# A change to a kernel

A Trainium2 kernel in raw Bass. Each change is traced through the code before it is run; then its result is given, and at the end why.

## The inputs

From the reference program:

~~~python
D_MODEL = 1024
BATCH = 1
SEQ = 1024
DEPTH = 2
DEC_BATCH = 8
DEC_SEQ = 1
PAST_LEN = 1024
PAGE_SIZE = 128
N_A_LAYERS = DEPTH // 2
N_B_LAYERS = DEPTH - N_A_LAYERS
D_RNN = D_MODEL
LRU_HEADS = 8
LRU_BLOCK = D_RNN // LRU_HEADS
LRU_CONV_W = 4
LRU_C = 8.0
N_HEADS = 16
HEAD_DIM = 64
N_KV_HEADS = 4
GROUP = N_HEADS // N_KV_HEADS
Q_WIDTH = N_HEADS * HEAD_DIM
L_CMP = 32
D_CMP = 16
CMP_HIDDEN = 128
L_SEL = 64
TOP_N = 8
WINDOW = 512
Q_BLOCK = 128
ROT_DIM = HEAD_DIM // 4
ROPE_THETA = 500000.0
N_KV_SLOTS = 4
D_FF = 3 * D_MODEL
FFN_CONV_W = 3
N_MOD = 6
EPS = 1e-6
NEG_INF = -1e30
FORCED_SCORE = 1e6
kernel_name = 'hawk_nsa_yoco_decode_step'
~~~

The reference program's inputs, by name, type and shape:

~~~text
x_prompt: float32 [1, 1024, 1024]
x_sample: float32 [8, 1, 1024]
c_prompt: float32 [1, 1024]
c_sample: float32 [8, 1024]
cache_nsa_kv: float32 [80, 128, 4, 4, 64]
page_table: int32 [8, 8]
state_nsa_win: float32 [8, 512, 2, 4, 64]
state_lru_h: float32 [1, 8, 1024]
state_lru_conv: float32 [1, 8, 3, 1024]
state_ffn_conv: float32 [2, 8, 2, 6144]
w_mod: float32 [2, 1024, 6144]
b_mod: float32 [2, 6144]
g_norm: float32 [2, 4, 1024]
w_lru_in: float32 [1, 1024, 2048]
b_lru_in: float32 [1, 2048]
w_lru_conv: float32 [1, 4, 1024]
b_lru_conv: float32 [1, 1024]
w_lru_gate: float32 [1, 2, 8, 128, 128]
b_lru_gate: float32 [1, 2, 1024]
lru_lambda: float32 [1, 1024]
w_lru_out: float32 [1, 1024, 1024]
g_kv: float32 [1024]
w_mod_kv: float32 [1024, 2048]
b_mod_kv: float32 [2048]
w_kv: float32 [1024, 1536]
pe_cmp: float32 [2, 32, 64]
w_cmp1: float32 [2, 2048, 128]
b_cmp1: float32 [2, 128]
w_cmp2: float32 [2, 128, 64]
w_nsa_qg: float32 [1, 1024, 1072]
w_nsa_out: float32 [1, 1024, 1024]
w_ffn_in: float32 [2, 1024, 6144]
w_ffn_conv: float32 [2, 3, 6144]
b_ffn_conv: float32 [2, 6144]
w_ffn_out: float32 [2, 3072, 1024]
~~~

## The kernel

This version passes the check below. Parts that the changes do not touch are left out, as marked.

~~~python
import numpy as np
import concourse.bass as bass
from concourse import mybir
F32 = mybir.dt.float32
F32R = mybir.dt.float32r
I32 = mybir.dt.int32
ALU = mybir.AluOpType
ACT = mybir.ActivationFunctionType
AXX = mybir.AxisListType.X
ds = bass.ds
P = 128
D = 1024
KT = D // P
NPR = 1024
NS = 8
TOK = NPR + NS
NCH = 3
# ... lines 18 to 36 left out
_names = [("b_mod", 112), ("g_norm", 72), ("b_lru_in", 16), ("w_lru_conv", 32), ("b_lru_conv", 8),
          ("b_lru_gate", 16), ("lam", 8), ("w_ffn_conv", 288), ("b_ffn_conv", 96), ("b_cmp1", 2)]
# ... lines 39 to 64 left out
def build(nc, a, o):
# ... lines 66 to 78 left out
    w_raw = [sb(f"w_raw{i}", [P, 1024]) for i in range(2)]
# ... lines 80 to 90 left out
    ts = sb("ts", [P, KT, NS])
# ... lines 92 to 102 left out
    sp2 = sb("sp2", [P, KT], offset=spots["v_new"] + 1536)
    sp2n = sb("sp2n", [P, KT], offset=spots["v_new"] + 1568)
    lhalf = sb("lhalf", [P, 1], offset=spots["v_new"] + 1600)
    rst = sb("rst", [P, KT + 1], offset=spots["v_new"] + 1664)
    assert at[0] <= 229368, at[0]
    def view(name, region, shape, dt=F32, at_byte=0):
        assert at_byte + 4 * int(np.prod(shape[1:])) <= REG * 5
        return sb(name, shape, dt, offset=reg[region] + at_byte)
    def pack(names, region):
        out, off = {}, 0
        for n, shape, dt in names:
            out[n] = view(n, region, shape, dt, off)
# ... lines 115 to 117 left out
    X = view("X", 4, [P, KT, TOK])
    HA = [view("hA_hi", 1, [P, KT, TOK], F32R), view("hA_lo", 2, [P, KT, TOK], F32R)]
    SS = [view("s_hi", 0, [P, KT, TOK], F32R), view("s_lo", 3, [P, KT, TOK], F32R)]
    HB = [view("hB_hi", 2, [P, KT, WIDE], F32R), view("hB_lo", 3, [P, KT, WIDE], F32R)]
    OS = [view("o_lo", 2, [P, KT, TOK], F32R), view("o_hi", 3, [P, KT, TOK], F32R)]
    XQ = view("xq", 4, [P, KT * TOK + 16])
    QR = XQ[:, 0:KT * TOK].rearrange("p (k t) -> p k t", t=TOK)
    Y = view("gelu_y", 3, [P, KT, TOK])
    O1 = view("O1", 1, [P, KT, TOK])
    O0 = view("O0", 0, [P, KT, TOK])
    G = [view("g_hi", 1, [P, PAIRS, TOK], F32R), view("g_lo", 1, [P, PAIRS, TOK], F32R, REG // 2)]
    mw = [view("mw_a", 2, [P, 4, 1024], F32, 16512), view("mw_b", 1, [P, 4, 1024], F32, 16512), None,
          view("mw_c", 3, [P, 4, 1024], F32, 16384)]
# ... lines 131 to 136 stand in the diff
    WX = [(view(f"wx_hi{r}", r, [P, 1024], F32R, 16640), view(f"wx_lo{r}", r, [P, 1024], F32R, 20736)) for r in range(2)]
    W2 = (view("w2_hi", 0, [P, 1024], F32R, 24832), view("w2_lo", 0, [P, 1024], F32R, 28928))
    F = pack([("ua", [P, WIDE + 2], F32), ("ub", [P, WIDE + 2], F32), ("wsum", [P, 48], F32), ("bq", [P, 2], F32), ("za", [P, TOK], F32), ("zb", [P, TOK], F32),
              ("gel", [P, TOK], F32), ("g32", [P, TOK], F32), ("fst", [P, 48, 2, NS], F32),
# ... lines 141 to 145 left out
    def kvbuf(name, shape, dt, off):
        return view(name, 0, shape, dt, off)
# ... lines 148 to 164 left out
    mt2 = [view("mt2_even", 3, [P, 2, NPR]), view("mt2_odd", 3, [P, 2, NPR], F32, 8192)]
# ... lines 166 to 169 left out
    q_keep = view("q_keep", 3, [P, 4, NS], F32, 33024)
# ... lines 171 to 179 left out
    OC = view("oc", 2, [P, KT, TOK])
    vall = view("vall", 0, [P, NS, PAGES, 256])
    sbuf_s = [view(f"pages{i}", 3 + i, [P, PAGES, 768]) for i in range(2)]
    skw = [view(f"kwin{i}", 3 + i, [P, 2, 512], F32, 24576) for i in range(2)]
    vwin = view("vwin", 3, [P, NS, 4, 256])
    pT = view("pT", 4, [P, 13, P])
    pnT = view("pnT", 4, [NS, 2, P], F32, 13 * 512)
    s_s = view("s_s", 4, [P, 1025], F32, 28672)
    wo_raw = view("wo_raw", 4, [P, 1024], F32, 8192)
    WO = (view("wo_hi", 4, [P, 1024], F32R, 12288), view("wo_lo", 4, [P, 1024], F32R, 16384))
# ... lines 190 to 214 left out
    both = nc.alloc_psum_tensor("PCD", [P, 2, 512], F32).ap()
    PC, PD = both[:, 0, :], both[:, 1, :]
    PS = [PA, PB]
    S = {}
    def sem(n):
        if n not in S:
            S[n] = nc.alloc_semaphore(n)
        return S[n]
# ... lines 223 to 244 left out
    def ffn_mod(pe, c, p):
        n = c * PAIRS + (p + 12)
        pe.wait_ge(sem("md_ev"), n)
        rows_of(pe, n * 16 + 16, PC)
# ... lines 249 to 254 left out
    def row_out(act, p, bank, rows=mr):
        act.wait_ge(sem("md_rows"), p + 1)
        after(act, sem("md_fold"), p)
        act.activation(rows, bank[:, 0:P], ACT.Copy).then_inc(sem("md_ev"), 1)
# ... lines 259 to 273 left out
    def mod_load(sp, p, tiles=mt):
# ... lines 275 to 296 left out
    ACC = {1: 2, 3: 2, 5: 0, 7: 2}
    Y_POOL, Y_DVE = (0, 1, 3, 4, 6), (2, 5, 7)
    Y_AT = {k: 26 + i for i, k in enumerate((0, 1, 3, 2, 4, 6, 5, 7))}
    Y_ROW = [NB[2][f"{n}_2"] for n in ("h0", "h1", "sq0", "t1", "sq1")]
# ... lines 301 to 307 stand in the diff
    def sq_of(n, k):
        r = ACC[n]
        return NB[r][f"sq{k % 2}_{r}"] if k else NB[r][f"t0_{r}"]
    THIRDS = [slice(i * CH, (i + 1) * CH) for i in range(NCH)]
# ... lines 312 to 320 left out
    def acc_add(dve, n, k):
        dve.wait_ge(sem("nsq_ready"), 10 * (n // 2) + k + 1)
        dve.drain()
        acc = sq_of(n, 0)
        dve.tensor_tensor(acc, acc, sq_of(n, k), ALU.add).then_inc(sem("acc_added"), 1)
    def acc_thirds(dve, n):
        acc, sq = sq_of(n, 0), sq_of(n, KT - 1)
        dve.drain()
        for i in range(NCH):
            dve.wait_ge(sem("nsq_ready"), 10 * (n // 2) + KT + i)
            dve.tensor_tensor(acc[:, THIRDS[i]], acc[:, THIRDS[i]], sq[:, THIRDS[i]], ALU.add).then_inc(sem("acc_added"), 1)
    def next_tiles(n):
        return {1: (T_FFN0, 24, 0), 3: (T_KV, 120, 1), 5: (T_FFN1, 149, 0)}[n]
    def first_hi(act, n):
# ... lines 335 to 337 left out
        act.activation(w_hi[(t + 1) % 2], w_raw[(t + 1) % 2], ACT.Copy).then_inc(sem("first_hi"), 1)
        act.wait_ge(sem(f"w_in{t % 2}"), 16 * ((t + 2) // 2 + 1))
        act.activation(WX[r][0], w_raw[t % 2], ACT.Copy).then_inc(sem("first_hi"), 1)
    def first_lo(dve, n, i):
# ... lines 342 to 344 left out
        dve.wait_ge(sem("w_split"), t + i)
        dve.tensor_tensor(lo, w_raw[(t + i) % 2], hi.bitcast(F32), ALU.subtract).then_inc(sem("w_split"), 1)
    def warm(pe, bank, products):
        for _ in range(products):
            pe.matmul(bank[:, 0:P], ident, ident, start=True, stop=True, skip_group_check=True)
    def stats(pe, n, evicted):
        warm(pe, PC, {1: 5, 3: 10, 5: 5, 7: 6}[n])
        pe.wait_ge(*evicted)
        acc = sq_of(n, 0)
        cols = PB[:, 2, 2 * P:2 * P + KT + 1] if n == 7 else PA[:, 0, 0:KT + 1]
        for i, cs in enumerate(((0, 1), (2, 3, 4), (5, 6, 7, 8))):
            pe.wait_ge(sem("acc_added"), 9 * (n // 2) + 7 + i)
            for c in cs:
                t = min(c * P, TOK - P)
                mm = pe.matmul(cols[:, c:c + 1], acc[:, t:t + P], ones[:, 0:1], start=True, stop=True, skip_group_check=True)
        mm.then_inc(sem("col_sums"), 1)
        pe.wait_ge(sem("rst_ready"), n)
        if n < 7:
# ... lines 363 to 370 left out
            warm(pe, PA[:, 1, :], 16)
# ... lines 372 to 379 left out
    def ffn_act(act, l):
        E0, D0, t0 = FFN_EV[l], FFN_DONE[l], (T_FFN0, T_FFN1)[l]
        act.wait_ge(sem("x_spill"), (64, 192)[l])
        def pair(c, p, mod):
            n = c * PAIRS + (p + FT * l)
            for b, u in enumerate(("ua", "ub")):
# ... lines 386 to 392 left out
                act.activation(c3(F[u][:, 2:2 + WIDE]), PS[(D0 + b) % 2][:, :, 0:CW], ACT.Copy).then_inc(sem("ev_act"), 1)
            if mod:
                row_out(act, c * PAIRS + (p + 12), PC)
            act.wait_ge(sem("conv_done"), n * 2 + 1)
            act.activation(F["gel"], F["za"], ACT.Gelu_apprx_tanh).then_inc(sem("gelu_ready"), 1)
        def first_sums():
            for n in range(KT):
                act.wait_ge(sem("tile_done"), D0 + 10 + n + 1)
                act.activation(c3(O0[:, n, :]), PS[(D0 + n) % 2][:, :, 0:CH], ACT.Copy).then_inc(sem("sum_out"), 1)
# ... lines 402 to 410 left out
    def ffn_dve(dve, l):
        t0 = (T_FFN0, T_FFN1)[l]
        D0 = FFN_DONE[l]
        dve.wait_ge(sem("x_spill"), (64, 192)[l])
# ... lines 415 to 466 left out
        def gated(c, p, n):
# ... lines 468 to 473 left out
            dve.tensor_tensor(G[1][:, p, :], F["g32"], G[0][:, p, :].bitcast(F32), ALU.subtract).then_inc(sem("g_ready"), 1)
        def last_gated(p, n, f):
            dve.wait_ge(sem("gelu_ready"), n + 1)
            for i in range(NCH):
# ... lines 478 to 488 left out
                dve.tensor_tensor(G[1][:, p, cs], F["g32"][:, cs], G[0][:, p, cs].bitcast(F32),
                                  ALU.subtract).then_inc(sem("g_third" if i < NCH - 1 else "g_ready"), 1)
# ... lines 491 to 534 left out
    def ffn_pe(pe, tile, norm_tiles, l):
# ... lines 536 to 544 left out
        def up(c, p, w, ws=None):
            for b in range(2):
                pe.wait_ge(sem("w_split"), w + b + 1)
# ... lines 548 to 552 left out
        def down(c, w, last_chunk=False):
            if last_chunk:
                pe.wait_ge(sem("w_split"), w + 1)
# ... lines 556 to 575 left out
            for d in range(1 if last_chunk else 0, 4):
                pe.wait_ge(sem("w_split"), w + d + 1)
# ... lines 578 to 620 left out
    def kv_act(act):
# ... lines 622 to 627 left out
        for n in range(12):
# ... lines 629 to 636 left out
            act.activation(c3(kb[n % 2]), PS[n % 2][:, :, 0:CW], ACT.Copy).then_inc(sem("ev_act"), 1)
# ... lines 638 to 647 left out
    def kv_pe(pe, tile, norm_tiles, first_tiles):
# ... lines 649 to 665 left out
        for n in range(2, 12):
            pe.wait_ge(sem("w_split"), T_KV + n + 1)
# ... lines 668 to 743 left out
    def edge_hi(dve, shift):
        dve.tensor_copy(HB[0][:, :, NPR:TOK], ts)
        dve.tensor_copy(HB[0][:, :, WIDE - 3:WIDE], mrows(shift)[:, :, 0:3])
        dve.tensor_copy(HB[0][:, :, TOK:TOK + NC], mrows(shift)).then_inc(sem("edge_hi"), 1)
        dve.drain()
    def edge_lo(dve, shift):
        dve.tensor_tensor(HB[1][:, :, NPR:TOK], ts, HB[0][:, :, NPR:TOK].bitcast(F32), ALU.subtract)
        dve.tensor_copy(HB[1][:, :, WIDE - 3:WIDE], mrows(shift)[:, :, 0:3])
        dve.tensor_tensor(HB[1][:, :, TOK:TOK + NC], mrows(shift), HB[0][:, :, TOK:TOK + NC].bitcast(F32),
                          ALU.subtract).then_inc(sem("edge_lo"), 1)
        dve.drain()
    def lo_row(dve, hn, scale, k):
        dve.wait_ge(sem("hi_done"), 8 * hn + k + 1)
        dve.scalar_tensor_tensor(HB[1][:, k, 0:NPR], X[:, k, 0:NPR], mcol(scale, k), HB[0][:, k, 0:NPR].bitcast(F32),
                                 ALU.mult, ALU.subtract).then_inc(sem("h_ready"), 1)
    def lo_rows(dve, hn, n, scale):
        turned = PC[:, 256:512].rearrange("p (h q x) -> p h q x", h=2, q=4)[:, :, :, 0]
        for k in range(KT):
            lo_row(dve, hn, scale, k)
            if k == 3:
                dve.wait_ge(sem("rms_spread2"), n - 1)
                dve.reciprocal(rst[:, 0:KT].rearrange("p (q h) -> p h q", h=2), turned)
                dve.reciprocal(rms[:, NPR:TOK], rms[:, NPR:TOK]).then_inc(sem("rms_inverted"), 1)
# ... lines 767 to 777 left out
    def norm_act(act, n, x_done, scale):
        r = NREG[n]
        root = NB[r][f"t0_{r}"][:, 0:256]
        for k in range(KT):
            act.wait_ge(sem("x_ready"), x_done + k + 1)
# ... lines 783 to 791 left out
        act.activation(rms[:, 512:1024], PD, ACT.Copy).then_inc(sem("rms_out"), 1)
    Q_EV, Q_DONE = 84, 132
    def q_pe(pe, tile):
        for n in range(2, 9):
            pe.wait_ge(sem("w_split"), T_Q + n + 1)
# ... lines 797 to 805 left out
    def q_act(act):
        act.wait_ge(sem("x_spill"), 128)
        for n in range(9):
            act.wait_ge(sem("tile_done"), Q_DONE + n + 1)
            after(act, sem("q_scaled"), n)
            act.activation(c3(q_rows(n)), PS[n % 2][:, :, 0:CW], ACT.Copy).then_inc(sem("ev_act"), 1)
# ... lines 812 to 816 left out
        act.activation(flat(C["ct"])[:, 0:2 * P], PC[:, 0:2 * P], ACT.Copy).then_inc(sem("cmp_hidden"), 1)
    def q_dve(dve):
# ... lines 819 to 829 left out
        dve.tensor_copy(ts, QR[:, :, NPR:TOK]).then_inc(sem("ts_kept"), 1)
# ... lines 831 to 921 left out
    def stage_c_act(act):
# ... lines 923 to 931 left out
        def exps(u):
            sc = blocks(pbuf[u % 2][:, 0:512], u % QT)
            act.wait_ge(sem("cs_ready"), u + 1)
            act.activation(sc, sc, ACT.Exp, scale=SCALE).then_inc(sem("ce_ready"), 1)
        exps(0)
        for u in range(16):
# ... lines 938 to 942 left out
            act.activation(flat(C["ct"]), PB[:, u % 2, :], ACT.Copy).then_inc(sem("ct_ready"), 1)
            row_out(act, 32 + u, PA[:, 2, :], mr2)
            act.wait_ge(sem("oc_mm"), u + 1)
            act.activation(OC[:, t * 4:t * 4 + 4, i * P:(i + 1) * P], PCD[u % 2].rearrange("p (r n) -> p r n", n=P),
                           ACT.Copy).then_inc(sem("oc_done"), 1)
# ... lines 948 to 980 left out
    def stage_c_dve(dve):
# ... lines 982 to 998 left out
        def lowered(u):
# ... lines 1000 to 1002 left out
            dve.tensor_tensor(blocks(pbuf[u % 2][:, 0:512], i), blocks(PA[:, u % 2, :], i), bn(C["cm"], i),
                              ALU.subtract).then_inc(sem("cs_ready"), 1)
# ... lines 1005 to 1206 left out
    def att_act(act):
        def copy_out(g):
# ... lines 1209 to 1211 left out
            act.activation(to, of, ACT.Copy).then_inc(sem("pt_ready"), 1)
# ... lines 1213 to 1226 left out
    def att_dve(dve):
# ... lines 1228 to 1255 left out
        for s in range(NG + LAG + 2):
            for u in range(NU):
                if UNIT_END[u] == s - 2:
                    dve.wait_ge(sem("exp_done"), 2 * (u + 1))
                    dve.reciprocal(psm[:, u % 16, :], psm[:, u % 16, :]).then_inc(sem("sum_inverted"), 1)
# ... lines 1261 to 1390 left out
    def out_first(pe):
        whi, wlo = WO
        def terms(k, c):
# ... lines 1394 to 1397 left out
        pe.wait_ge(sem("w_split"), T_O + 1)
# ... lines 1399 to 1412 left out
    def smp_act(act):
        def keys_out(q):
            act.wait_ge(sem("page_used"), 2 * q + 2)
            for c in range(2):
                p = 32 * turned(q, c)
                act.activation(s_s[32 * q:32 * q + 32, c * 512:(c + 1) * 512], PA[p:p + 32, c, :], ACT.Copy).then_inc(sem("keys_out"), 1)
# ... lines 1419 to 1429 left out
        for n, (buf, w) in enumerate(((s_c, 63), (s_w, 513), (s_s, 1025))):
            if n == 2:
                act.wait_ge(sem("sT_done"), 1)
                act.activation(pT[:, 8:12, :].rearrange("p k n -> p (k n)"), PC, ACT.Copy)
                act.activation(pnT[:, 1, :], PB[0:NS, 1, P:2 * P], ACT.Copy).then_inc(sem("pT_early"), 1)
                act.wait_ge(sem("sT_done"), 2)
                act.activation(pT[0:64, 12, :], PD[0:64, 0:P], ACT.Copy).then_inc(sem("pT_early"), 1)
# ... lines 1437 to 1440 left out
        act.activation(pT[:, 0:4, :].rearrange("p k n -> p (k n)"), PA[:, 0, :], ACT.Copy).then_inc(sem("pT_half"), 1)
        act.wait_ge(sem("vwin_used"), 1)
        for k in range(KT):
            act.activation(OS[1][:, k, 0:NPR], OC[:, k, 0:NPR], ACT.Copy).then_inc(sem("o_hi"), 1)
        act.wait_ge(sem("so_copied"), 1)
        act.activation(OS[1][:, :, NPR:TOK], OC[:, :, NPR:TOK], ACT.Copy).then_inc(sem("o_hi"), 1)
    def smp_dve(dve):
# ... lines 1448 to 1450 left out
        for b in range(2):
            for par in range(2):
                for t in range(2):
                    for half in range(2):
                        hs = slice(64 * half, 64 * half + 64)
                        c0 = 16 * par + 8 * t + 4 * half
                        rows4 = ts[hs, 4 * t:4 * t + 4, par:NS:2] if b == 0 else \
# ... lines 1458 to 1460 left out
        for s in range(NS):
            dve.wait_ge(sem("skc_done"), s + 1)
            dve.tensor_copy(kcs, PC[:, 0:126].rearrange("p (t n) -> p t n", n=63))
# ... lines 1464 to 1470 left out
        def normalised(n, buf, w, gate):
            dve.wait_ge(sem("sexp_done"), n + 1)
            dve.reciprocal(ssum[:, n:n + 1], ssum[:, n:n + 1])
# ... lines 1474 to 1522 left out
        def low(k, cols):
# ... lines 1524 to 1526 left out
            dve.tensor_tensor(dst, src, hi.bitcast(F32), ALU.subtract).then_inc(sem("o_ready"), 1)
# ... lines 1528 to 1536 left out
        rows4 = PC.rearrange("p (a t s x) -> p a t s x", a=2, t=2, s=2)
# ... lines 1538 to 1583 left out
    def _(sp):
# ... lines 1585 to 1589 left out
        def tile_load(t, b):
            after(sp, sem("w_split"), t - 1)
            src = a["w"][t] if isinstance(t, int) else a["w"][ds(t, 1)].rearrange("o p n -> (o p) n")
            sp.dma_start(w_raw[b], src).then_inc(sem(f"w_in{b}"), 16)
# ... lines 1594 to 1636 left out
        def spill(x_done):
            for k in range(0, KT, 2):
                sp.wait_ge(sem("x_ready"), x_done - KT + k + 2)
                sp.dma_start(x_dram[:, k * TOK:(k + 2) * TOK],
# ... lines 1641 to 1648 stand in the diff
            sp.dma_start(F["fst"].rearrange("p a b c -> p (a b c)"), a[f"fst{l}"]).then_inc(sem("st_in"), 16)
            if l == 0:
                for p in range(1, PAIRS):
                    if p == 3:
# ... lines 1653 to 1670 left out
        spill(16)
# ... lines 1672 to 1706 left out
        sp.wait_ge(sem("x_ready"), 24 + 1)
# ... lines 1708 to 1711 left out
                sp.wait_ge(sem("x_ready"), Y_AT[k])
# ... lines 1713 to 1720 left out
    def _(pool):
        def split(t, b, landed, done, into=None, raw=None):
            hi, lo = into or (w_hi[b], w_lo[b])
            raw = w_raw[b] if raw is None else raw
            pool.wait_ge(sem(f"w_in{b}"), landed)
            after(pool, sem("tile_done"), done)
            pool.tensor_tensor(hi, raw, zero.broadcast_to([P, 1024]), ALU.add)
            pool.drain()
            pool.tensor_tensor(lo, raw, hi.bitcast(F32), ALU.subtract).then_inc(sem("w_split"), 1)
        def first_splits(t0, n, d0):
            for i in (0, *range(3, n)):
                if i == 3:
                    pool.wait_ge(sem("w_split"), t0 + 3)
                done = d0 + (-1, 0, 0, 2, 1)[i] if i < 5 else d0 + i - 1
                split(None, (t0 + i) % 2, 16 * ((t0 + i) // 2 + 1), done)
        def splits(t0, n, d0):
            rolled(pool, 0, n // 2, lambda i: [split(None, (t0 + c) % 2, i * 16 + 16 * ((t0 + c) // 2 + 1),
                                                     i * 2 + (d0 + c - 1)) for c in range(2)])
            if n % 2:
                split(None, (t0 + n - 1) % 2, 16 * ((t0 + n - 1) // 2 + 1), d0 + n - 2)
        def ffn_splits(t0, d0):
            first_splits(t0, 8, d0)
            done = [-1, 0, 1, 2, 4, 6, 8, 10, 11, 12, 13, 14]
            rolled(pool, 1, CHUNKS, lambda c: [split(None, (t0 + i) % 2, c * 96 + 16 * ((t0 + 8 - 12 + i) // 2 + 1),
                                                     c * 16 + (d0 - 8 + done[i])) for i in range(12)])
            for i, d in enumerate((-1, 0, 2, 4)):
# ... lines 1747 to 1754 stand in the diff
        pool.wait_ge(sem("uc_ready"), KT)
        split(None, 1, 16 * (T_LRUO // 2 + 1), 16)
        pool.wait_ge(sem("w_split"), T_LRUO + 3)
        for n, done in ((3, 18), (4, 17), (5, 20), (6, 21), (7, 22)):
            split(None, n % 2, 16 * ((T_LRUO + n) // 2 + 1), done)
# ... lines 1760 to 1765 left out
        split(None, T_O % 2, 16 * (T_O // 2 + 1), 140, WO, wo_raw)
        for i in range(1, 8):
            split(None, (T_O + i) % 2, 16 * ((T_O + i) // 2 + 1), 140 + i, None)
        ffn_splits(T_FFN1, 149)
        for i, k in enumerate(Y_POOL):
            pool.wait_ge(sem("x_ready"), Y_AT[k])
            pool.tensor_tensor(X[:, k, 0:NPR], Y_ROW[i][:, 0:NPR], X[:, k, 0:NPR], ALU.add).then_inc(sem("y_pool"), 1)
    @block.scalar
    def _(act):
# ... lines 1775 to 1781 stand in the diff
                    act.wait_ge(sem(f"x_in{k // 2}"), 16)
                if k >= 3:
                    act.wait_ge(sem("sq_used"), k - 2)
                act.activation(x_squares(k), X[:, k, :], ACT.Square).then_inc(sem("sq_ready"), 1)
            for b in range(2):
                act.wait_ge(sem(f"w_in{b}"), 16)
                act.activation(w_hi[b], w_raw[b], ACT.Copy).then_inc(sem("first_act"), 1)
# ... lines 1789 to 1792 left out
            act.activation(rms[:, 0:NPR], flat(PB[:, 0:2, :]), ACT.Copy)
            act.activation(rms[:, NPR:TOK], PB[:, 2, P - NS:P], ACT.Copy).then_inc(sem("first_act"), 1)
        def first_row_out(q):
            act.wait_ge(sem("mod_mm"), q + 2)
            act.activation(mrow[:, q, :], PC[:, 0:2 * P], ACT.Copy).then_inc(sem("mod_row"), 1)
        def root(n):
# ... lines 1799 to 1801 left out
            if n < 7:
                act.wait_ge(sem("rst_ready"), n + 1)
                for half in range(2):
                    act.activation(rms[:, half * 512:half * 512 + 512], PCD[half], ACT.Copy).then_inc(sem("row_out"), 1)
        def first_rows():
            for k in range(KT):
                act.wait_ge(sem("t_ready"), T_AT[k])
# ... lines 1809 to 1813 left out
                act.activation(h[:, 0:NPR], t[:, 0:NPR], ACT.Identity, bias=mcol(0, k),
                               scale=mcol(1, k)).then_inc(sem("hi_done"), 1)
                if k in (1, 2, 4):
                    first_row_out({1: 1, 2: 2, 4: 3}[k])
# ... lines 1818 to 1823 stand in the diff
            for c in range(NCH):
                act.wait_ge(sem("gate_mm"), j * 3 + c + 1)
                act.activation(mark, deps[0:1, :], ACT.Copy)
                if c == 0:
                    after(act, sem("ti_used"), j)
                cs = slice(c * CH, (c + 1) * CH)
                act.activation(L["tr"][:, cs], PC[:, 0:CH], ACT.Tanh, bias=v("b_lru_gate", j), scale=0.5)
# ... lines 1831 to 1833 left out
            sc = sp2[:, j:j + 1] if isinstance(j, int) else sp2[:, ds(j, 1)]
            sn = sp2n[:, j:j + 1] if isinstance(j, int) else sp2n[:, ds(j, 1)]
            after(act, sem("lq_used"), j)
            act.activation(L["lq"], L["tr"], ACT.Exp, bias=sn, scale=sn)
            act.activation(L["tr"], L["tr"], ACT.Tanh, bias=sc, scale=sc)
            act.drain()
            act.activation(L["lq"], L["lq"], ACT.Identity, bias=lhalf, scale=0.5).then_inc(sem("t3_ready"), 1)
# ... lines 1841 to 1843 left out
        def lru_tail():
            j = KT - 1
            row_out(act, j, PD)
            for c in range(NCH):
# ... lines 1848 to 1857 left out
                act.activation(L["lq"][:, cs], L["tr"][:, cs], ACT.Exp, bias=sp2n[:, j:j + 1], scale=sp2n[:, j:j + 1])
                act.activation(L["tr"][:, cs], L["tr"][:, cs], ACT.Tanh, bias=sp2[:, j:j + 1], scale=sp2[:, j:j + 1])
                act.drain()
                act.activation(L["lq"][:, cs], L["lq"][:, cs], ACT.Identity, bias=lhalf, scale=0.5).then_inc(sem("t3_ready"), 1)
# ... lines 1862 to 1865 left out
        def lru_y(j):
            act.drain()
            act.wait_ge(sem("tile_done"), j * 2 + 1)
            act.activation(mark, deps[0:1, :], ACT.Copy)
            act.activation(c3(kslice(Y, j)), PA[:, :, 0:CH], ACT.Gelu_apprx_tanh, bias=v("b_lru_in", j)).then_inc(sem("ev_act"), 1)
        def lru_u(j):
            act.drain()
            act.wait_ge(sem("tile_done"), j * 2 + 2)
            act.activation(mark, deps[0:1, :], ACT.Copy)
# ... lines 1875 to 1880 left out
        act.wait_ge(sem("lru_prep"), 2)
# ... lines 1882 to 1893 left out
        act.wait_ge(sem("w_in0"), 16 * ((T_LRUO + 2) // 2 + 1))
        act.activation(WX[1][0], w_raw[0], ACT.Copy).then_inc(sem("wx_hi"), 1)
        row_out(act, 8, PC)
        for n in range(KT - 1):
            act.wait_ge(sem("tile_done"), 16 + n + 1)
            square(act, 1, n, PS[n % 2][:, :, 0:CH])
            act.activation(c3(O1[:, n, :]), PS[n % 2][:, :, 0:CH], ACT.Copy).then_inc(sem("ev_act"), 1)
            if 2 <= n < 5:
                row_out(act, 8 + n - 1, PC)
# ... lines 1903 to 1931 left out
        for n in range(KT - 1):
            act.wait_ge(sem("tile_done"), 141 + n + 1)
            square(act, 5, n, PS[n % 2][:, :, 0:CH])
            act.activation(c3(O1[:, n, :]), PS[n % 2][:, :, 0:CH], ACT.Copy).then_inc(sem("ev_act"), 1)
# ... lines 1936 to 1946 left out
        for i, k in enumerate(Y_DVE):
            act.wait_ge(*((sem("col_sums"), 4), (sem("col_sums"), 4), (sem("x_ready"), Y_AT[2]))[i])
            act.activation(Y_X[i], X[:, k, 0:NPR], ACT.Copy).then_inc(sem("row_out"), 1)
    @block.tensor
    def _(pe):
        def tile(t, ws, ps, acts, K=KT, kw=P, off=0, h0=None, between=None, hs="h_ready", width=CH, freed=None):
# ... lines 1953 to 1962 left out
                    mm.then_inc(sem(freed), 1)
                if between and k >= KT - NCH:
                    between(k - (KT - NCH))
# ... lines 1966 to 1971 stand in the diff
                t = min(c * P, TOK - P)
                mm = pe.matmul(PA[:, 0, c:c + 1], acc[:, t:t + P], ones[:, 0:1], start=True, stop=True, skip_group_check=True)
            mm.then_inc(sem("sq_used"), 1)
# ... lines 1975 to 1978 left out
        def mod_rows(q):
            pe.wait_ge(sem(f"mw_in{q}"), 32)
            for k in range(KT // 2):
                for e in range(2):
                    for h in range(2):
                        g, kk = 64 * e + 32 * h, 4 * h + k
                        mm = pe.matmul(PC[g:g + 32, 0:2 * P].rearrange("p (s n) -> p s n", n=P), csil[:, NC * kk:NC * kk + 32],
                                       mw[q][:, 2 * e:2 * e + 2, kk * P:(kk + 1) * P], start=(k == 0),
                                       stop=(k == KT // 2 - 1), skip_group_check=True)
            mm.then_inc(sem("mod_mm"), 1)
        def mod_turn(q):
            pe.wait_ge(sem("mod_row"), ROW_AT[q])
            for s in range(2):
                n = (q % 2 * 2 + s) * P
                mm = pe.transpose(PD[:, n:n + P], mrow[:, q, s * P:(s + 1) * P], ident)
            mm.then_inc(sem("mod_tr"), 1)
        def first_pair():
            def terms(b, k, w, x):
                for c in range(NCH):
                    mm = pe.matmul(PS[b][:, c, 0:CH], w[b][:, k * P:(k + 1) * P], x[:, k, c * CH:(c + 1) * CH],
# ... lines 1999 to 2006 stand in the diff
                for b in range(2):
                    pe.wait_ge(sem("w_split"), b + 1)
                    terms(b, k, w_hi, HA[0])
# ... lines 2010 to 2019 stand in the diff
                    pe.wait_ge(sem("x_norm"), 5)
                    pe.wait_ge(sem("h_ready"), k + 1)
                    terms(b, k, w_hi, HA[0])
                    terms(b, k, w_lo, HA[0])
                    mm = terms(b, k, w_hi, HA[1])
                mm.then_inc(sem("tile_done"), 1)
        first_norm()
        mod_rows(0)
        mod_turn(0)
        first_pair()
        def norm_tiles(t, p0, hn, evicted, n):
            r = NREG[n]
            root = NB[r][f"t0_{r}"]
            for b in range(2):
                pe.wait_ge(sem("w_split"), t + b + 1)
                after(pe, sem("ev_act"), evicted + b)
            hi_pairs = ((w_hi, HB[0]), (w_lo, HB[0]))
            def terms(b, k, pairs, first, last, thirds=range(NCH)):
# ... lines 2038 to 2042 left out
            def row_sums(k):
                pe.wait_ge(sem("sq_ready"), 4 * n + k + 1)
                sq = NB[r][f"sq{k % 2}_{r}"]
                for q in range(4):
                    mm = pe.matmul(PC[32 * q:32 * q + 32, 0:256], ones[:, 0:32], sq[:, 256 * q:256 * q + 256],
                                   start=(k == 0), stop=(k == KT - 1), skip_group_check=True)
                mm.then_inc(sem("sq_used"), 1)
            for k in range(KT):
                pe.wait_ge(sem("hi_done"), 8 * hn + k + 1)
                for b in range(2):
                    terms(b, k, hi_pairs, k == 0, False, (0, 1) if k < 2 else range(NCH))
                if k == 1:
                    pe.wait_ge(sem("edge_hi"), hn if hn < 4 else 4)
                    for b in range(2):
                        for early in range(2):
                            terms(b, early, hi_pairs, early == 0, False, (2,))
# ... lines 2059 to 2063 left out
            def turn():
                pe.wait_ge(sem("sqrt_done"), n + 1)
                for half in range(2):
                    mm = pe.transpose(PC[:, (2 + half) * P:(3 + half) * P], root[:, half * P:(half + 1) * P], ident)
# ... lines 2068 to 2073 left out
            for k, b in [(k, b) for k in range(KT - 2) for b in range(2)] + [(6, 0), (7, 0), (6, 1), (7, 1)]:
                pe.wait_ge(sem("h_ready"), 8 * hn + k + 1)
                mm = terms(b, k, ((w_hi, HB[1]),), False, k == KT - 1)
# ... lines 2077 to 2082 left out
        def first_tiles(t, p0, hn, evicted, between):
            def terms(b, k, pairs, thirds, first, last):
# ... lines 2085 to 2090 left out
            pe.wait_ge(sem("w_split"), t + 1)
            after(pe, sem("ev_act"), evicted)
            for k in range(KT):
                pe.wait_ge(sem("hi_done"), 8 * hn + k + 1)
                terms(0, k, hi_pairs, (0, 1), k == 0, False)
            pe.wait_ge(sem("edge_hi"), hn)
            for k in range(KT):
                terms(0, k, hi_pairs, (2,), k == 0, False)
            pe.wait_ge(sem("w_split"), t + 2)
            after(pe, sem("ev_act"), evicted + 1)
            for k in range(KT):
                terms(1, k, hi_pairs, range(NCH), k == 0, False)
            between()
            pe.wait_ge(sem("edge_lo"), hn)
            for b in range(2):
                for k in range(KT):
                    if b == 0:
                        pe.wait_ge(sem("h_ready"), 8 * hn + k + 1)
                    mm = terms(b, k, ((w_hi, HB[1]),), range(NCH), False, k == KT - 1)
# ... lines 2110 to 2113 left out
        def gate_chunk(j, c):
# ... lines 2115 to 2119 left out
            if c == 0 and not (isinstance(j, int) and j == 0):
                fold_of(pe, j, PC[:, CH:CH + P])
            x = L["uc"][:, c * CH:(c + 1) * CH]
            pe.matmul(PC[:, 0:CH], L["gw"][:, 0:P], x, start=True, stop=True)
# ... lines 2124 to 2126 left out
        def lru_pair(j):
            for b in range(2):
                pe.wait_ge(sem("w_split"), j * 2 + b + 1)
                after(pe, sem("ev_act"), j * 2 + b - 1)
                tile(None, W2 if isinstance(j, int) and b == 0 else b, b, HA,
# ... lines 2132 to 2144 left out
        pe.wait_ge(sem("w_split"), T_LRUO + 1)
# ... lines 2146 to 2165 left out
        pe.wait_ge(sem("w_split"), T_LRUO + 2)
        for k in range(7):
            out_terms(1, k)
        rows_of(pe, 16 * 9, PC)
# ... lines 2170 to 2175 left out
        def out_rest(pe):
            for n in range(1, KT):
                pe.wait_ge(sem("w_split"), T_O + n + 1)
                pe.wait_ge(sem("ev_act"), 93 + n - 1)
                tile(None, (T_O + n) % 2, n % 2, [OS[1], OS[0]])
        for n in range(2, KT):
            pe.wait_ge(sem("w_split"), T_LRUO + n + 1)
# ... lines 2183 to 2186 left out
            if n < 5:
                pe.wait_ge(sem("md_ev"), 8 + n - 1)
                rows_of(pe, 16 * (9 + n - 1), PC)
# ... lines 2190 to 2205 left out
    def _(dve):
# ... lines 2207 to 2209 left out
        dve.wait_ge(sem("const_in"), 16 * 4)
        dve.tensor_scalar(vec[:, VC["g_norm"]:VC["g_norm"] + 72], vec[:, VC["g_norm"]:VC["g_norm"] + 72],
                          32.0, None, ALU.mult)
# ... lines 2213 to 2239 stand in the diff
            dve.tensor_tensor(x_squares(0), x_squares(0), x_squares(k), ALU.add).then_inc(sem("sq_used"), 1)
        for b in range(2):
            dve.wait_ge(sem("first_act"), b + 2)
# ... lines 2243 to 2256 stand in the diff
        def first_modulation(q):
            dve.wait_ge(sem("mod_tr"), q + 1)
            n = q % 2 * 2 * P
            parts = PD[:, n:n + 2 * P].rearrange("p (s e h c) -> p s e h c", s=2, e=2, h=2)
            both_of = modT[:, 0:FIRST, :].rearrange("p (s k) c -> p s k c", s=2)[:, :, 2 * q:2 * q + 2, :]
            bias = vec[:, 0:FIRST].rearrange("p (s k) -> p s k", s=2)[:, :, 2 * q:2 * q + 2]
            dve.tensor_tensor(both_of, parts[:, :, :, 0, 0:NC], bias.unsqueeze(3).broadcast_to([P, 2, 2, NC]), ALU.add)
            dve.drain()
            dve.tensor_tensor(both_of, both_of, parts[:, :, :, 1, 0:NC], ALU.add)
            dve.drain()
            k0 = 2 * q
            scale, shift = modT[:, KT + k0:KT + k0 + 2, :], modT[:, k0:k0 + 2, :]
            dve.scalar_tensor_tensor(scale, scale, 1.0, vb("g_norm", k0, 2, NC), ALU.add, ALU.mult)
            dve.drain()
            dve.memset(dmark, 0.0).then_inc(sem("t_ready"), 1)
            edge, cols = ts[:, k0:k0 + 2, :], slice(NPR, TOK)
            dve.tensor_tensor(edge, edge, scale[:, :, 1:NC], ALU.mult)
            dve.drain()
            dve.tensor_tensor(edge, edge, shift[:, :, 1:NC], ALU.add)
            dve.drain()
            dve.tensor_copy(HA[0][:, k0:k0 + 2, cols], edge)
            dve.drain()
            dve.tensor_tensor(HA[1][:, k0:k0 + 2, cols], edge, HA[0][:, k0:k0 + 2, cols].bitcast(F32),
                              ALU.subtract).then_inc(sem("x_norm"), 1)
        def first_rows():
            def normed(k):
                dve.tensor_tensor(NB[0][f"t{k % 2}_0"][:, 0:NPR], X[:, k, 0:NPR], rms[:, 0:NPR], ALU.mult).then_inc(sem("t_ready"), 1)
# ... lines 2284 to 2300 stand in the diff
            dve.wait_ge(sem("sqrt_done"), n + 1)
            dve.reciprocal(rst, rst).then_inc(sem("rst_ready"), 1)
            dve.tensor_copy(HB[0][:, :, WIDE - 3:WIDE], mrows(shift)[:, :, 0:3])
            dve.tensor_copy(HB[0][:, :, TOK:TOK + NC], mrows(shift))
            dve.wait_ge(sem("x_back"), (16, 32, 48, 64)[r])
            def samples():
                dve.wait_ge(sem("rms_spread"), n)
                normed_samples(src, PB[:, 2, P - NS:P])
                dve.tensor_tensor(ts, ts, msamp(gate), ALU.mult)
                dve.drain()
                dve.tensor_tensor(X[:, :, NPR:TOK], X[:, :, NPR:TOK], ts, ALU.add)
                dve.drain()
                dve.tensor_tensor(ts, X[:, :, NPR:TOK], msamp(scale), ALU.mult)
                dve.drain()
                dve.tensor_copy(HB[0][:, :, NPR:TOK], ts).then_inc(sem("edge_hi"), 1)
# ... lines 2316 to 2320 left out
                                         X[:, k, 0:NPR], ALU.mult, ALU.add).then_inc(sem("x_ready"), 1)
# ... lines 2322 to 2332 left out
            dve.tensor_tensor(HB[1][:, :, NPR:TOK], ts, HB[0][:, :, NPR:TOK].bitcast(F32), ALU.subtract)
            dve.tensor_copy(HB[1][:, :, WIDE - 3:WIDE], mrows(shift)[:, :, 0:3])
            dve.tensor_tensor(HB[1][:, :, TOK:TOK + NC], mrows(shift), HB[0][:, :, TOK:TOK + NC].bitcast(F32), ALU.subtract)
            dve.drain()
            dve.tensor_tensor(ts, X[:, :, NPR:TOK], X[:, :, NPR:TOK], ALU.mult)
            dve.drain()
            dve.tensor_reduce(rms[:, NPR:TOK], ts.rearrange("p k s -> p s k"), AXX, ALU.add).then_inc(sem("edge_lo"), 1)
# ... lines 2340 to 2343 left out
        def last_residual():
            rows = flat(PB[:, 0:2, :])
            dve.wait_ge(sem("sqrt_done"), 8)
            dve.reciprocal(rst, rst).then_inc(sem("rst_ready"), 1)
# ... lines 2348 to 2352 left out
                scaled(Y_POOL[i], Y_ROW[i]).then_inc(sem("x_ready"), 1)
# ... lines 2354 to 2356 left out
                dve.tensor_tensor(X[:, k, 0:NPR], X[:, k, 0:NPR], Y_X[i], ALU.add).then_inc(sem("x_ready"), 1)
            normed_samples(O0, PB[:, 2, P - NS:P])
            dve.tensor_tensor(ts, ts, msamp(11), ALU.mult)
            dve.drain()
            dve.tensor_tensor(X[:, :, NPR:TOK], X[:, :, NPR:TOK], ts, ALU.add).then_inc(sem("x_ready"), 1)
# ... lines 2362 to 2377 left out
        for k in (1, 2):
            dve.tensor_tensor(ts, L["lst"][:, :, k, :], vb("w_lru_conv", 8 * k, KT, NS), ALU.mult)
            dve.drain()
            dve.tensor_tensor(tmp, tmp, ts, ALU.add)
            dve.drain()
        dve.tensor_tensor(tmp, tmp, vb("b_lru_conv", 0, KT, NS), ALU.add).then_inc(sem("lru_prep"), 1)
# ... lines 2384 to 2396 left out
        def lru_decay(j):
# ... lines 2398 to 2403 left out
            dve.scalar_tensor_tensor(q, am, 2.0, q, ALU.subtract, ALU.mult)
            dve.drain()
            dve.scalar_tensor_tensor(am, tr, 1.0, q, ALU.subtract, ALU.mult)
            dve.scalar_tensor_tensor(q, ti, -1.0, q, ALU.mult, ALU.mult).then_inc(sem("ti_used"), 1)
            dve.drain()
        def lru_state(j):
# ... lines 2410 to 2412 left out
            dve.tensor_tensor(ts[:, 0, :], am[:, NPR:TOK], kslice(L["lh0"], j), ALU.mult)
            dve.drain()
            dve.tensor_tensor_scan(hs[:, 0:NPR], am[:, 0:NPR], q[:, 0:NPR], 0.0, ALU.mult, ALU.add)
            dve.tensor_tensor(hs[:, NPR:TOK], q[:, NPR:TOK], ts[:, 0, :], ALU.add).then_inc(sem("lq_used"), 1)
# ... lines 2417 to 2423 left out
            dve.tensor_tensor(kslice(SS[1], j), hs, kslice(SS[0], j).bitcast(F32), ALU.subtract).then_inc(sem("s_ready"), 1)
            dve.drain()
        def lru_tail():
            j = KT - 1
            tr, ti, q, am, uc, hs = (L[n] for n in ("tr", "ti", "lq", "am", "uc", "hs"))
            for c in range(NCH):
# ... lines 2430 to 2435 left out
                dve.scalar_tensor_tensor(q[:, cs], am[:, cs], 2.0, q[:, cs], ALU.subtract, ALU.mult)
                dve.drain()
                dve.scalar_tensor_tensor(am[:, cs], tr[:, cs], 1.0, q[:, cs], ALU.subtract, ALU.mult)
                dve.scalar_tensor_tensor(q[:, cs], ti[:, cs], -1.0, q[:, cs], ALU.mult, ALU.mult)
                dve.drain()
            for c in range(NCH):
# ... lines 2442 to 2445 left out
                if c == NCH - 1:
                    dve.tensor_tensor(ts[:, 0, :], am[:, NPR:TOK], kslice(L["lh0"], j), ALU.mult)
                dve.drain()
                dve.tensor_tensor_scan(hs[:, ps], am[:, ps], q[:, ps], hs[:, c * CH - 1:c * CH] if c else 0.0, ALU.mult, ALU.add)
                if c == NCH - 1:
                    dve.tensor_tensor(hs[:, NPR:TOK], q[:, NPR:TOK], ts[:, 0, :], ALU.add)
# ... lines 2452 to 2459 left out
                dve.tensor_tensor(SS[1][:, j, cs], y[:, cs], SS[0][:, j, cs].bitcast(F32),
                                  ALU.subtract).then_inc(sem("s_ready"), 1)
            dve.wait_ge(sem("w_split"), T_LRUO + 2)
            dve.wait_ge(sem("wx_hi"), 1)
            dve.tensor_tensor(WX[1][1], w_raw[0], WX[1][0].bitcast(F32), ALU.subtract).then_inc(sem("w_split"), 1)
            dve.drain()
        pair = PC[:, CH:CH + P]
# ... lines 2467 to 2650 left out
~~~

## The check

Each version is built for the chip and then run in the instruction-level simulator with its race detector on. The run must end, and the outputs must be finite and agree with the reference within bounds. A version can fail by a data race, a semaphore race, a deadlock, NaN or inf, wrong values, a read of memory that it has not written, or a refusal by the build. The simulator fills memory that was never written with NaN and refuses most reads of bytes that still belong to an earlier tile.

## Change 1, to the kernel above

~~~diff
--- before.py
+++ after.py
@@ -131,6 +131,7 @@
     mw[2] = mw[0]
     mrow = view("mrow", 3, [P, 4, 256])
     cT = view("cT", 3, [P, KT * NC], F32, 8192)
+    lamb = view("lamb", 3, [P, KT, NS], F32, 8704)
     def norm_bufs(region):
         return pack([(f"{n}_{region}", [P, TOK], F32) for n in ("sq0", "sq1", "t0", "t1", "h0", "h1")], region)
     NB = {r: norm_bufs(r) for r in (0, 1, 2)}
@@ -301,7 +302,7 @@
     Y_X = [flat(both), flat(PA[:, 0:2, :]), flat(both)]
     HI_AT = (2, 3, 5, 7, 8, 10, 11, 12)
     ROW_AT = (1, 4, 6, 9)
-    T_AT = (3, 3, 6, 6, 9, 9, 12, 12)
+    T_AT = (2, 3, 5, 6, 8, 9, 11, 12)
     def x_squares(k):
         return NB[0][f"sq{k % 2}_0"] if k else NB[0]["h0_0"]
     GB = [(PC[:, 0:CH], PD[:, 0:CH]), (PB[:, 0, 0:CH], PB[:, 1, 0:CH]), (PB[:, 2, 0:CH], PC[:, 0:CH])]
@@ -1641,8 +1642,8 @@
                              X[:, k:k + 2, :].rearrange("p k t -> p (k t)")).then_inc(sem("x_spill"), 16)
         def ffn_loads(l, t0, x_done, h_done):
             stream(t0, t0 + 4)
+            spill(x_done)
             tile_load(t0 + 4, (t0 + 4) % 2)
-            spill(x_done)
             tile_load(t0 + 5, (t0 + 5) % 2)
             sp.wait_ge(sem("h_ready"), h_done)
             sp.wait_ge(sem("x_spill"), (64, 192)[l])
@@ -1747,8 +1748,7 @@
                 split(None, (t0 + i) % 2, 16 * ((t0 + 68 + i) // 2 + 1), d0 + 88 + d)
         pool.memset(zero, 0.0)
         pool.drain()
-        pool.wait_ge(sem("w_split"), 2)
-        split(None, 0, 32, 0, W2)
+        pool.wait_ge(sem("w_split"), 3)
         split(None, 1, 32, 2)
         splits(T_LRU + 4, 12, 4)
         split(None, 0, 16 * (T_LRUO // 2 + 1), 15)
@@ -1775,7 +1775,7 @@
         act.wait_ge(sem("const_in"), 16 * 4)
         act.activation(csil[:, 0:KT * NC], cT, ACT.Silu).then_inc(sem("csil_ready"), 1)
         act.wait_ge(sem("lru_prep"), 1)
-        act.activation(sp2, ts[:, :, 0], ACT.Exp).then_inc(sem("first_act"), 1)
+        act.activation(sp2, lamb[:, :, 0], ACT.Exp).then_inc(sem("first_act"), 1)
         def first_squares():
             for k in range(KT):
                 if k % 2 == 0:
@@ -1818,6 +1818,8 @@
         first_squares()
         first_row_out(0)
         first_rows()
+        act.wait_ge(sem("w_in0"), 32)
+        act.activation(W2[0], w_raw[0], ACT.Copy).then_inc(sem("first_act"), 1)
         def lru_gates(j):
             act.activation(mark, deps[0:1, :], ACT.Tanh)
             row_out(act, j, PD)
@@ -1966,6 +1968,7 @@
             mm.then_inc(sem("tile_done"), 1)
         def first_norm():
             pe.wait_ge(sem("csil_ready"), 2)
+            warm(pe, PC, 56)
             pe.wait_ge(sem("sq_used"), KT - 1)
             acc = x_squares(0)
             for c in range(KT + 1):
@@ -1999,8 +2002,10 @@
                                    start=(k == 0 and w is w_hi and x is HA[0]), stop=(k == KT - 1 and x is HA[1]))
                 return mm
             for k in range(KT - 2):
-                if k in (2, 4):
-                    mod_rows({2: 2, 4: 3}[k])
+                if k == 1:
+                    mod_turn(1)
+                if k in (2, 3):
+                    mod_rows(k)
                 pe.wait_ge(sem("mod_row"), HI_AT[k])
                 if k % 2 == 0:
                     pe.wait_ge(sem("x_norm"), k // 2 + 2)
@@ -2010,10 +2015,10 @@
                     terms(b, k, w_lo, HA[0])
                 if k == 0:
                     mod_rows(1)
+                if k in (2, 3):
+                    mod_turn(k)
                 pe.wait_ge(sem("h_ready"), k + 1)
                 terms(0, k, w_hi, HA[1])
-                if k in (1, 2, 4):
-                    mod_turn({1: 1, 2: 2, 4: 3}[k])
                 terms(1, k, w_hi, HA[1])
             for b in range(2):
                 for k in (KT - 2, KT - 1):
@@ -2213,27 +2218,8 @@
         dve.tensor_scalar(vec[:, VC["b_lru_gate"]:VC["b_lru_gate"] + 16], vec[:, VC["b_lru_gate"]:VC["b_lru_gate"] + 16],
                           0.5, None, ALU.mult)
         lam = vec[:, VC["lam"]:VC["lam"] + 8]
-        dve.tensor_scalar(ts[:, :, 1], lam, -1.0, 0.0, ALU.mult, ALU.max)
-        dve.scalar_tensor_tensor(ts[:, :, 0], lam, -1.0, lam, ALU.mult, ALU.min).then_inc(sem("lru_prep"), 1)
-        dve.wait_ge(sem("first_act"), 1)
-        y, y2, acc = ts[:, :, 2], ts[:, :, 3], ts[:, :, 4]
-        dve.tensor_scalar(y, sp2, 2.0, None, ALU.add)
-        dve.drain()
-        dve.reciprocal(y2, y)
-        dve.drain()
-        dve.tensor_tensor(y, sp2, y2, ALU.mult)
-        dve.drain()
-        dve.tensor_tensor(y2, y, y, ALU.mult)
-        dve.drain()
-        dve.tensor_scalar(acc, y2, 4.0 / 17, 4.0 / 15, ALU.mult, ALU.add)
-        def series(terms):
-            for n in terms:
-                dve.drain()
-                dve.tensor_tensor(acc, acc, y2, ALU.mult)
-                dve.drain()
-                dve.tensor_scalar(acc, acc, 4.0 / n, None, ALU.add)
-            dve.drain()
-        series((13, 11, 9))
+        dve.tensor_scalar(lamb[:, :, 1], lam, -1.0, 0.0, ALU.mult, ALU.max)
+        dve.scalar_tensor_tensor(lamb[:, :, 0], lam, -1.0, lam, ALU.mult, ALU.min).then_inc(sem("lru_prep"), 1)
         for k in range(1, KT):
             dve.wait_ge(sem("sq_ready"), k + 1)
             dve.drain()
@@ -2243,14 +2229,31 @@
             dve.tensor_tensor(w_lo[b], w_raw[b], w_hi[b].bitcast(F32), ALU.subtract).then_inc(sem("w_split"), 1)
         dve.wait_ge(sem("sqrt_done"), 1)
         dve.reciprocal(rst, rst).then_inc(sem("x_norm"), 1)
-        series((7, 5, 3, 1))
-        dve.tensor_tensor(acc, acc, y, ALU.mult)
-        dve.drain()
-        dve.scalar_tensor_tensor(sp2, ts[:, :, 1], 2.0, acc, ALU.mult, ALU.add)
-        dve.drain()
-        dve.tensor_scalar(sp2n, sp2, -2.0, None, ALU.mult)
-        dve.memset(lhalf, 0.5)
-        dve.drain()
+        def decay_rates():
+            y, y2, acc = lamb[:, :, 2], lamb[:, :, 3], lamb[:, :, 4]
+            dve.wait_ge(sem("first_act"), 1)
+            dve.tensor_scalar(y, sp2, 2.0, None, ALU.add)
+            dve.drain()
+            dve.reciprocal(y2, y)
+            dve.drain()
+            dve.tensor_tensor(y, sp2, y2, ALU.mult)
+            dve.drain()
+            dve.tensor_tensor(y2, y, y, ALU.mult)
+            dve.drain()
+            dve.tensor_scalar(acc, y2, 4.0 / 17, 4.0 / 15, ALU.mult, ALU.add)
+            for n in (13, 11, 9, 7, 5, 3, 1):
+                dve.drain()
+                dve.tensor_tensor(acc, acc, y2, ALU.mult)
+                dve.drain()
+                dve.tensor_scalar(acc, acc, 4.0 / n, None, ALU.add)
+            dve.drain()
+            dve.tensor_tensor(acc, acc, y, ALU.mult)
+            dve.drain()
+            dve.scalar_tensor_tensor(sp2, lamb[:, :, 1], 2.0, acc, ALU.mult, ALU.add)
+            dve.drain()
+            dve.tensor_scalar(sp2n, sp2, -2.0, None, ALU.mult)
+            dve.memset(lhalf, 0.5)
+            dve.drain()
         def normed_samples(src, r=rms[:, NPR:TOK]):
             dve.tensor_tensor(ts, src[:, :, NPR:TOK], r.unsqueeze(1).broadcast_to([P, KT, NS]), ALU.mult)
             dve.drain()
@@ -2284,17 +2287,21 @@
             dve.wait_ge(sem("first_act"), 4)
             normed_samples(X)
             normed(0)
+            first_modulation(0)
             normed(1)
-            first_modulation(0)
             for k in range(KT):
                 dve.wait_ge(sem("hi_done"), k + 1)
                 dve.tensor_tensor(HA[1][:, k, 0:NPR], NB[0][f"h{k % 2}_0"][:, 0:NPR], HA[0][:, k, 0:NPR].bitcast(F32),
                                   ALU.subtract).then_inc(sem("h_ready"), 1)
+                if k == 1:
+                    first_modulation(1)
                 if k + 2 < KT:
                     normed(k + 2)
-                if k in (1, 3, 5):
-                    first_modulation((k + 1) // 2)
-            dve.drain()
+                if k in (2, 3):
+                    first_modulation(k)
+            dve.wait_ge(sem("first_act"), 5)
+            dve.tensor_tensor(W2[1], w_raw[0], W2[0].bitcast(F32), ALU.subtract).then_inc(sem("w_split"), 1)
+            decay_rates()
         def residual(r, n, src, gate, scale, shift):
             b = NB[NREG[n]]
             first_lo(dve, n, 1)
~~~

### Trace

**Step 1. Hunks in order.**
- a: new view `lamb`, region 3 byte 8704, [P,8,8] F32.
- b: `T_AT`, thresholds on `t_ready`.
- c: in `ffn_loads`, `spill(x_done)` precedes `tile_load(t0 + 4, ...)`; touches `x_ready`, `x_spill`, `w_split`, `w_in`.
- d: Pool drops the W2 split and waits `w_split` 3.
- e: ACT's Exp reads `lamb[:, :, 0]`.
- f: ACT copies `w_raw[0]` to `W2[0]`, fifth `first_act`.
- g: 56 warm products into PC.
- h: `mod_turn` and `mod_rows` move in `first_pair` (PC, PD, `mod_row`, `mod_tr`, `mod_mm`).
- i: DVE scratch moves from `ts` to `lamb`; the series becomes `decay_rates`, run after the rows.
- j: DVE `first_rows` is reordered, and DVE writes `W2[1]` with a `w_split` increment.

**Step 2. Does `lamb` overlap live bytes?** `scale[:, :, 1:NC]` matches NS = 8 samples, so NC = 9 and `cT` covers 8192 to 8192+288 = 8480. `mrow` is 0 to 4096. `mw_c` starts at 16384. `lamb` is 8704 to 8960, clear of all three. `Y` row 2 is 8256 to 12384 and does cover it, but ACT passes `act.wait_ge(sem("lru_prep"), 2)` before the LRU rows. The second `lru_prep` increment ends the DVE conv preparation, which is printed after `first_rows` and so after `decay_rates` in the text; the calling line of `first_rows` is left out. The region of the `L` buffers is left out too.

**Step 3. Who writes `lamb` before its reads?** DVE writes column 1, then column 0 with `lru_prep`; ACT waits `lru_prep` 1 before Exp. Columns 2, 3, 4 are each written in `decay_rates` before being read, with a drain between. Column 1 is read after many drains. `sp2` comes from ACT with `first_act` 1, and `decay_rates` waits for that. Keeping the scratch out of `ts` is necessary, since `normed_samples(X)` now fills `ts` before the series runs; no series access to `ts` remains.

**Step 4. `t_ready` by hand.** New DVE order: normed(0)=1, modulation(0)=2, normed(1)=3. k=0: normed(2)=4. k=1: modulation(1)=5, normed(3)=6. k=2: normed(4)=7, modulation(2)=8. k=3: normed(5)=9, modulation(3)=10. k=4: normed(6)=11. k=5: normed(7)=12. ACT row k needs normed(k) and modulation(k//2): 2, 3, 5, 6, 8, 9, 11, 12. That is exactly the new `T_AT`. The `t0`/`t1` reuse also holds: normed(k+2) follows `dve.wait_ge(sem("hi_done"), k + 1)`.

**Step 5. `mod_row` on ACT.** `HI_AT` and `ROW_AT` fit one count per row and one per row-out: row-out 0 =1, hi0=2, hi1=3, row-out 1 =4, hi2=5, row-out 2 =6, hi3=7, hi4=8, row-out 3 =9, then 10, 11, 12. The increment for the hi rows is in left-out lines; the unchanged constants agree with this sequence.

**Step 6. Can the moved turns deadlock?** PE k=0 needs hi0 (`t_ready` 2) and `x_norm` 2, both from modulation(0), whose `mod_turn(0)` is already issued. PE then issues `mod_rows(1)`. At k=1 `mod_turn(1)` waits `mod_row` 4: hi1 needs `t_ready` 3, and row-out 1 needs `mod_mm` 3, already issued. DVE k=1 runs modulation(1), freeing ACT row 2 at `t_ready` 5. PE k=2 issues `mod_rows(2)`, waits `mod_row` 5 and `x_norm` 3, then `mod_turn(2)` waits 6, met by row-out 2. DVE modulation(2) gives `t_ready` 8. PE k=3 issues `mod_rows(3)`, waits 7 (hi3, `t_ready` 6), then `mod_turn(3)` waits 9. That requires hi4, hence `t_ready` 8, which needs only `mod_tr` 3, issued in trip 2. Row-out 3 needs `mod_mm` 5, just issued. DVE's modulation(3) then completes, and rows 6 and 7 follow. No cycle.

**Step 7. PC and PD collisions.** The Trainium skill (PSUM) says two engines on one bank and quadrant collide even at disjoint columns, so the two halves of PD do not protect each other. `mod_turn(1)` writes PD while DVE could be reading for modulation(0)? PE passed `x_norm` 2 at k=0, an increment after those reads. `mod_turn(2)`: `x_norm` 3 at k=2 covers modulation(1). `mod_turn(3)`: k=3 is odd and has no `x_norm` wait, which is the suspicious one. Its `mod_row` 9 lies after hi4, which waited `t_ready` 8, the `dmark` memset behind drained PD reads of modulation(2). Ordered. For PC, `mod_rows(2)` follows `mod_turn(1)` (row-out 1 done) and `mod_rows(3)` follows `mod_turn(2)` (row-out 2 done).

**Step 8. W2 and `w_split`.** ACT waits `w_in0` 32, tile 2's landing, since each load adds 16. Its `first_act` is fifth: Exp 1, two weights 2 and 3, rms 4. DVE waits 5, subtracts, and posts `w_split` 3. Pool waits 3 before posting 4, so the posts are ordered. SP's tile 4 load into `w_raw[0]` waits 3, after both readers. W2 begins at 24832, past the region 0 normalisation buffers (6·4128 = 24768). PE's use of W2 for pair 1 waits `w_split` 3, and ACT's high part is carried through DVE's wait. Hi by ACT Copy and lo by DVE subtract are forms already used for tiles 0 and 1.

**Step 9. Is `w_split` 3 too late for SP?** It now needs modulation(3), thus `mw_in2` and `mw_in3`. If SP issued tile 4 before those loads, the queue would lock. The order of those SP lines is left out, so this remains an open risk without a printed fault.

**Step 10. Warm products.** PE reads `ident` after `csil_ready` 2. ACT's own `csil_ready` follows `const_in` 64; the line loading `ident` is left out. PC has no printed earlier user, and `mod_rows(0)` follows on the same queue with `start=(k == 0)`.

**Step 11. Spill order.** `spill(x_done)` waits `x_ready`, produced by DVE's residual. That needs tiles up to t0+2, statistics, `x_back` and rows; none of the printed waits asks for tile t0+4. Tile t0+4 merely loads later. `x_spill` totals stay the same.

**Step 12. Removed drain.** The final `dve.drain()` of the row loop is gone. The W2 subtract shares no operand with the last HA[1] row, and `decay_rates` contains drains before later code.

**Step 13. Weighing.** Every printed count and bank order closes. The riskiest new access is the PD write of `mod_turn(3)`, closed by ROW_AT[3] = 9 together with T_AT[4] = 8. The residual doubts are the unseen SP order and `ident`'s load. The forecast is a pass.

Verdict before the run: it passes the check (chance of passing: 83 in 100).

### Result

The version failed with a data race.

~~~text
RaceCondition: Single-core race (core 0)
WRITE(X_73) without proper synchronization with prior op READ(X_73) that updates x_spill to 16, but this WRITE only waited on x_spill >= 0. The prior op is SDMA packets on HWDGE queue of SP (qSPDynamicHW) engines 0,1,2,3,4,5,6,7,8,9,10,11,12,13,14,15 (#70 on engine 0).
Prior Instruction I-338 :  SP DMACopy wait:S[x_ready]>=2 out=[dt.float32@x_dram_set:[[8256, 128], [1, 2064]]] in=[dt.float32@X_73_set:[[8256, 128], [1, 2064]]] queue=qSPDynamicHW mode=Copy oob_is_err=True cce_op=AluOpType.bypass single_packet=False ant_dge_precooked=True  update:S[x_spill]+=16
Current Instruction I-27722 : DVE TensorTensor out=[dt.float32@X_73_set+1024:[[8256, 128], [1032, 8], [1, 8]]] in=[dt.float32@X_73_set+1024:[[8256, 128], [1032, 8], [1, 8]], dt.float32@ts_61_set:[[64, 128], [1, 64]]] op=AluOpType.add 
~~~

## Trying a fix

DVE's in-place add to X's sample columns (I-27722, offset 1024, eight rows of 8) is not ordered after the SP copy I-338, which reads whole rows 0 and 1, samples included, after only `x_ready` 2. That is `spill(8)` at k = 0, in layer 0. `samples()` posts `edge_hi`, while `x_ready` is posted by the prompt rows, so an early row count need not cover the samples; its call is left out, and likely follows row 1. Before hunk c, `tile_load(t0 + 4, ...)` stood first and its `after(sp, sem("w_split"), t - 1)` held SP until `t0 + 3`, likely DVE's third `first_lo` behind the samples. The swap removed that guard for both layers. A repair must restore it; a wait ahead of `spill` keeps the new order.

~~~diff
--- before.py
+++ after.py
@@ -1643,4 +1643,5 @@
         def ffn_loads(l, t0, x_done, h_done):
             stream(t0, t0 + 4)
+            after(sp, sem("w_split"), t0 + 3)
             spill(x_done)
             tile_load(t0 + 4, (t0 + 4) % 2)
~~~

The wait has the same count as the one in `tile_load(t0 + 4, ...)`, which ordered the spill in the passing kernel, and it serves both layers. It adds no increment and needs no tile beyond t0+2. Tile t0+4 still loads after the spill; no printed residual wait needs that tile, so a deadlock is unlikely. The remaining risk is another fault after I-27722 that the early stop hid, above all in the left-out lines. Chance of passing: 87 in 100.

The patched version passed the check.

The run confirms that a `w_split` wait at `t0 + 3` orders the samples' add before the spill; the patched version was not run on a chip. This cures the fault and keeps the swap, but gives up any spill before that count. "A repair must restore it" is too strict: a wait for the `edge_hi` post of `samples()`, which comes behind the add and its drain, would also order the spill after the add. "DVE's third `first_lo`" is wrong: `first_splits` leaves offset 0 to Pool, so the post of `t0 + 3` would be DVE's second, for offset 2. That call and the place of `samples()` are guesses at left-out lines.

## Why change 1 failed

The rule, from the message, is that a write needs an order with the DMA's read. A row count gives it only for writers that come before the counted post. The protection in the passing kernel was a wait for another purpose, freeing a weight buffer, inside the load ahead on SP.

A chip is exposed too: the Trainium skill (Trainium Architecture — The Big Picture) calls unsynchronised concurrent access to the same memory a real hazard.

The trace in hindsight. Step 11 went wrong. It treated the move as a deadlock question: it listed what `x_ready` needs, found that no printed wait asks for tile t0+4, and closed with "`x_spill` totals stay the same". The first part holds, as the patched version runs to the end with that load after the spill. But the step did not ask what the wait inside `tile_load(t0 + 4, ...)` had ordered for the DMA behind it.

The printed code gave the warning: the spill takes `X[:, k:k + 2, :]`, the last tensor operand of the counted operation is `X[:, k, 0:NPR]`, and `samples()` writes `X[:, :, NPR:TOK]` with its only printed increment, `edge_hi`, on a later copy.

Step 13's "Every printed count and bank order closes" passed over this access, since step 11 had not set it against its writers. Its naming of the PD write of `mod_turn(3)` as the riskiest new access, its short list of residual doubts and its forecast of a pass were therefore wrong. The counts in steps 4, 6, 7 and 8 stand on recounting. The open SP order in step 9 was not the failure.

To carry over. When a DMA moves ahead of another operation on its queue, list the waits it loses, and check that every writer of every column it reads, and every other access to the bytes it writes, is still ordered before it or after it, as by a wait for its completion, not only the rows its semaphore counts.
